# A change to a kernel

A Trainium2 kernel in raw Bass. Each change is traced through the code before it is run; then its result is given, and at the end why.

## The inputs

From the reference program:

~~~python
D_MODEL = 1024
BATCH = 1
SEQ = 1024
DEPTH = 1
MEM_LEN = 256
RW_HEADS = 8
RW_HEAD_DIM = 64
RW_WIDTH = RW_HEADS * RW_HEAD_DIM
DECAY_LORA = 64
AAA_LORA = 64
GATE_LORA = 128
RW_COLS = 3 * RW_WIDTH + DECAY_LORA + AAA_LORA + GATE_LORA
GN_EPS = 64e-5
ML_HEADS = 4
ML_HEAD_DIM = 128
ML_WIDTH = ML_HEADS * ML_HEAD_DIM
ML_CONV = 4
ML_CHUNK = 64
ML_COLS = 4 * ML_WIDTH + 2 * ML_HEADS
ML_NORM_EPS = 1e-6
IN_COLS = RW_COLS + ML_COLS + 2 * D_MODEL
D_FF = 2816
FFN_HALF = 0.5
XA_HEADS = 4
XA_HEAD_DIM = D_MODEL // XA_HEADS
NORM_EPS = 1e-5
kernel_name = "hybrid_rwkv7_mlstm_macaron_memxattn"
~~~

The reference program's inputs, by name, type and shape:

~~~text
x: float32 [1, 1024, 1024]
mem: float32 [1, 256, 1024]
ffn1_norm: float32 [1, 1024]
ffn1_w_gate: float32 [1, 1024, 2816]
ffn1_w_up: float32 [1, 1024, 2816]
ffn1_w_down: float32 [1, 2816, 1024]
mix_norm: float32 [1, 1024]
w_in: float32 [1, 1024, 5896]
rw_mu: float32 [1, 1792]
rw_w0: float32 [1, 512]
rw_w2: float32 [1, 64, 512]
rw_a0: float32 [1, 512]
rw_a2: float32 [1, 64, 512]
rw_g2: float32 [1, 128, 512]
rw_k_k: float32 [1, 512]
rw_k_a: float32 [1, 512]
rw_r_k: float32 [1, 8, 64]
rw_gn_w: float32 [1, 512]
rw_gn_b: float32 [1, 512]
ml_conv_w: float32 [1, 4, 1024]
ml_conv_b: float32 [1, 1024]
ml_i_b: float32 [1, 4]
ml_f_b: float32 [1, 4]
ml_norm: float32 [1, 512]
w_up_rw: float32 [1, 512, 1024]
w_up_ml: float32 [1, 512, 1024]
w_out: float32 [1, 1024, 1024]
xa_norm: float32 [1, 1024]
mem_norm: float32 [1, 1024]
xa_wq: float32 [1, 1024, 1024]
xa_wkv: float32 [1, 1024, 2048]
xa_wo: float32 [1, 1024, 1024]
ffn2_norm: float32 [1, 1024]
ffn2_w_gate: float32 [1, 1024, 2816]
ffn2_w_up: float32 [1, 1024, 2816]
ffn2_w_down: float32 [1, 2816, 1024]
final_norm: float32 [1024]
~~~

## The kernel

This version passes the check below. Parts that the changes do not touch are left out, as marked.

~~~python
from contextlib import ExitStack, nullcontext
import numpy as np
import concourse.bass as bass
from concourse import mybir
P = 128
D = 1024
T = 1024
KD = D // P
HALF = 512
NHALF = T // HALF
MEM = 256
FF = 2816
FFC = FF // P
FF_PARTS = (8, 8, 6)
SEG = 128
NSEG = T // SEG
NH = 8
HD = 64
RC = 4
MH = 4
XH = 4
RW_UNITS = 14
ML_UNITS = 16
GATES = 2 * KD
FILLS = GATES * NHALF
FILL_AT = (5, 8, 11, 14, 16, 19, 22, 25, 28)
PLAIN = 2
HROWS = 2 * KD + 1
# ... lines 29 to 58 left out
class Steps:
    def __init__(self, sem, names):
        self.sem, self.names, self.n = sem, names, len(names)
        self.where = {name: k + 1 for k, name in enumerate(names)}
        self.next = 0
        assert len(self.where) == self.n
    def sig(self, name):
        assert self.names[self.next % self.n] == name, (name, self.names[self.next % self.n])
# ... lines 67 to 91 left out
def layer_kernel(nc, a, out):
    ctx = ExitStack()
    sems = {}
    def sem(name):
        if name not in sems:
            sems[name] = ctx.enter_context(nc.semaphore(name))
        return sems[name]
# ... lines 99 to 101 left out
    zrw_d = dram("zrw_d", [RW_UNITS, P, T])
    zml_d = dram("zml_d", [ML_UNITS, P, T])
    gates_d = dram("gates_d", [2, KD, P, T])
    gw_d = dram("gw_d", [GATES, P, 2 * KD * P])
    h_d = dram("h_d", [NHALF, P, HROWS * HALF])
# ... lines 107 to 111 left out
    def place(group, after, name, shape, dt=F32):
# ... lines 113 to 115 left out
        assert top[group] <= end, (group, name, top[group] - end)
# ... lines 117 to 133 left out
    s1 = nc.alloc_sbuf_tensor_at("s1", [P, T], F32, offset=edge - 4096)
    nrx = nc.alloc_sbuf_tensor_at("nrx", [P, T], F32, offset=edge - 12288)
    assert top["ffn"] <= edge - 12288, top["ffn"] - edge
    nsq = nc.alloc_sbuf_tensor_at("nsq", [P, 2, T], F32, offset=edge - 8192)
    def inside(first, byte, name, shape, dt=F32):
        at = top[first] + byte
        assert at + int(np.prod(shape[1:])) * 4 <= edge
# ... lines 141 to 147 left out
    assert dead + 2 * ROW <= base + 4 * NCONST
# ... lines 149 to 152 left out
    zs = place("mix", "small", "zs", [P, RW_UNITS, SEG])
# ... lines 154 to 187 left out
    assert graw_at + 2 * ROW <= top["x"] + ROW + 64
    ifr, brow, grow = (nc.alloc_sbuf_tensor_at(n, [MH, T], F32, offset=top["x"] + (k + 2) * ROW + 64)
                       for k, n in enumerate(("ifr", "brow", "grow")))
    assert top["x"] + 5 * ROW + 64 <= top["mix"]
# ... lines 192 to 195 left out
    top["fill"] = top["mix"]
    hq = place("fill", None, "hq", [P, HROWS, HALF], F32R)
    gw = place("fill", None, "gw", [P, 2, 2, KD * P], F32R)
    ev = place("fill", None, "ev", [P, 2, HALF])
    graw = nc.alloc_sbuf_tensor_at("graw", [P, 2, KD * P], F32, offset=graw_at)
    assert top["fill"] <= edge, top["fill"] - edge
# ... lines 202 to 208 left out
    def in_h(byte, name, shape, dt=F32):
        assert byte + int(np.prod(shape[1:])) * 4 <= 2 * KD * ROW
# ... lines 211 to 222 left out
    assert top["x"] + (2 * KD - 2) * KD * P * 4 <= top["ffn"]
# ... lines 224 to 227 left out
    G = [nc.alloc_psum_tensor(f"G{n}", [P, NHALF, HALF], F32) for n in range(4)]
    def flat(ap):
        return ap.rearrange("p a b -> p (a b)")
    def con(col, n=P, rows=P):
        return cst[0:rows, col:col + n]
# ... lines 233 to 245 left out
    xr_in = sem("xr_in")
    zero_made = sem("zero_made")
    pool_ready = sem("pool_ready")
    raw_in = [sem("raw_in0"), sem("raw_in1")]
    kv_in = [sem(f"kv_in{n}") for n in range(2 * KD - 2)]
    hi_made = sem("hi_made")
    split_made = sem("split_made")
    unit_used = sem("unit_used")
    act_free = sem("act_free")
    dve_free = sem("dve_free")
    phase_end = sem("phase_end")
    dve_seq = sem("dve_seq")
    act_seq = sem("act_seq")
    a_hi = sem("a_hi")
    a_lo = sem("a_lo")
    norm_sum = sem("norm_sum")
    norm_ms = sem("norm_ms")
    norm_r = sem("norm_r")
    z_out = [sem("z_out0"), sem("z_out1")]
    silu_made = sem("silu_made")
    nrm_made = sem("nrm_made")
    h_out = sem("h_out")
    rows_out = sem("rows_out")
    graw_in = [sem("graw_in0"), sem("graw_in1")]
    gate_split = sem("gate_split")
# ... lines 271 to 276 stand in the diff
    zo_in = sem("zo_in")
    rows_made = sem("rows_made")
    gtoks_pe, gtoks_made = sem("gtoks_pe"), sem("gtoks_made")
    store = sem("store")
    nsq_act = Steps(sem("nsq_act"), ["sq0", "sq1"])
    nsq_dve = Steps(sem("nsq_dve"), ["add0", "add1"])
    nh_act = Steps(sem("nh_act"), ["c0", "c1"])
    nh_dve = Steps(sem("nh_dve"), ["l0", "l1"])
    mh_act = Steps(sem("mh_act"), ["c0", "c1"])
    mh_dve = Steps(sem("mh_dve"), ["h0", "h1", "l0", "l1"])
    rp_dve = Steps(sem("rp_dve"), [f"{x}{r}" for r in range(2) for x in "sdm"])
    cv_dve = Steps(sem("cv_dve"), [f"{x}{r}" for r in range(2) for x in ("s", "t0", "t1", "t2", "t3")])
    gt_dve = sem("gt_dve")
    y_in = [sem(f"y_in{n}") for n in range(KD)]
    y_hi, y_lo = sem("y_hi"), sem("y_lo")
    sg_in = [sem("sg_in0"), sem("sg_in1")]
    mg_act = Steps(sem("mg_act"), ["s0", "h0", "s1", "h1"])
    mg_dve = Steps(sem("mg_dve"), ["p0", "q0", "mo0", "l0", "p1", "q1", "mo1", "l1"])
    l_pe, l_act, l_pool = (Steps(sem(n), x) for n, x in (("l_pe", L_PE), ("l_act", L_ACT), ("l_pool", L_POOL)))
    f_pe, f_act, f_dve, f_pool = (Steps(sem(n), x) for n, x in (
        ("f_pe", F_PE), ("f_act", F_ACT), ("f_dve", F_DVE), ("f_pool", F_POOL)))
    b_pe, b_act, b_dve, b_pool = (Steps(sem(n), x) for n, x in (
        ("b_pe", B_PE), ("b_act", B_ACT), ("b_dve", B_DVE), ("b_pool", B_POOL)))
    m_pe, m_act, m_dve, m_pool = (Steps(sem(n), x) for n, x in (
        ("m_pe", M_PE), ("m_act", M_ACT), ("m_dve", M_DVE), ("m_pool", M_POOL)))
# ... lines 302 to 311 left out
    for f in (1, 2):
        if f == 2:
            stream += [(["rw_in"], PLAIN, 8, 0), (["rw_in"], RW_UNITS - PLAIN, 8, PLAIN), (["ml_in"], 2 * MH, 8, 0),
                       (["if_in"], 1, 8, 0), (["ml_in"], MH, 8, 2 * MH), (["ml_in"], MH, 8, 3 * MH), (["up"], KD, 8, 0), (["w_out"], KD, 8, 0), (["wq"], KD, 8, 0),
                       (["wkv"], 2 * KD, 8, 0), (["wo"], KD, 8, 0)]
        first = 0
        for part, c_ in enumerate(FF_PARTS):
            stream.append(([f"wg{f}", f"wu{f}"], c_, 8, first))
            stream.append(([f"wd{f}_{part}"], KD, c_, 0))
            first += c_
    def runs():
        u = 0
        for names, n, tiles, first in stream:
            yield names, n, tiles, first, u
            u += n * len(names)
    staged = {("rw_in", PLAIN): 0, ("ml_in", 2 * MH): RW_UNITS - PLAIN}
    assert RW_UNITS - PLAIN + MH == GATES
# ... lines 329 to 334 left out
        def advance(self, unit=0, act=0, dve=0, a=0, z=0, norm=0, norms=0):
# ... lines 336 to 353 left out
        return eng.Fori(0, n) if n > 1 else nullcontext(0)
    def pipelined(eng, iteration, ahead=None):
        if ahead:
            ahead(0)
            iteration(0, True, False)
            with eng.Fori(1, NSEG - 1) as i:
                iteration(i, True, True)
            iteration(NSEG - 1, True, True, more=False)
        else:
            iteration(0, True, False)
            with eng.Fori(1, NSEG) as i:
                iteration(i, True, True)
        iteration(NSEG, False, True)
    def bank_act(n):
        return G[n % 2]
    def bank_dve(n):
        return G[2 + n % 2]
    @block.sync
    def _(sp):
        def segment(ap, i):
            return ap.rearrange("u p t -> p u t")[:, :, bass.ds(i * SEG, SEG)]
        def decays(i):
            for n, dst in enumerate((argb, Eb, nmb)):
                src = rows_d[n][:, bass.ds(i * SEG, SEG)].partition_broadcast(P)
                sp.dma_start(dst[:], src).then_inc(bc_in, 16)
# ... lines 379 to 384 stand in the diff
            sp.wait_ge(fill_made, f + 1)
            if f + 2 < FILLS:
                gate_weights(f + 2)
        def fill_store(f):
            sp.wait_ge(ev_made, f + 2)
            if f + 1 == GATES:
                tokens(1)
            h = f // GATES
            sp.dma_start(gates_u[f % GATES][:, h * HALF:(h + 1) * HALF], ev[:, f % 2]).then_inc(ev_out[f % 2], 16)
        def segment_io(i):
            more = i < NSEG - 1
            for f in segment_fills(i):
                fill_weights(f)
                fill_store(f)
                if f == FILL_AT[i] and more:
                    sp.wait_ge(*f_dve.at("Mu", i))
                    sp.dma_start(zs[:], segment(zrw_d, i + 1)).then_inc(zs_in, 16)
                    sp.wait_ge(*m_dve.at("qe", i))
                    sp.dma_start(zm[:, 0:3 * MH], segment(zml_d[0:3 * MH], i + 1)).then_inc(zm_in, 16)
            sp.wait_ge(*m_pool.at("y3", i))
            sp.dma_start(segment(y_d[0:RC], i), myo[:]).then_inc(ym_out, 16)
            if more:
                decays(i + 1)
                sp.dma_start(zm[:, 3 * MH:], segment(zml_d[3 * MH:], i + 1)).then_inc(zo_in, 16)
        def mixers_io():
            for k in range(2):
                sp.wait_ge(gw_out[k], (GATES // 2 + 1) * 16)
# ... lines 412 to 423 stand in the diff
            for f in range(FILL_AT[NSEG], FILLS - 2):
                fill_weights(f)
                fill_store(f)
            sp.wait_ge(phase_end, 3 * MIX_DONE)
        for k in range(2):
            sp.sem_inc(gw_out[k], 16)
            sp.sem_inc(ev_out[k], 16)
        for names, n, tiles, first, u0 in runs():
            w, m = tiles * P, len(names)
            def load(k, name, idx, u):
                sp.wait_ge(split_made, u + (credit - 1))
                sp.dma_start(raw[:, k, 0:w], a[name][idx]).then_inc(raw_in[k], 16)
            def store_split(k, g):
                sp.wait_ge(gate_split, g * 2 + 6)
                sp.dma_start(gw_d[g], gw[:, k].rearrange("p s c -> p (s c)").bitcast(F32)).then_inc(gw_out[k], 16)
            if names == ["up"]:
# ... lines 440 to 446 stand in the diff
                sp.wait_ge(unit_used, u0 + credit)
                for u in range(2, n):
                    sp.dma_start(rawkv[:, u - 2, :], a["wkv"][u]).then_inc(kv_in[u - 2], 16)
                continue
            stage = staged.get((names[0], first))
            rounds = 1 if m % 2 == 0 or n == 1 else 2
            def body(i, peeled):
                for r in range(rounds):
                    for j, name in enumerate(names):
                        o = r * m + j
                        load((u0 + o) % 2, name, i * rounds + (r + first), i * (rounds * m) + (u0 + o))
                    if stage is not None:
                        g = i * rounds + (r + stage)
                        if peeled and r == 0:
                            sp.wait_ge(nrm_made, 1)
                            sp.wait_ge(store, KD * 16)
                        sp.wait_ge(gate_split, g * 2 + 2)
                        sp.dma_start(graw[:, r], a["gates_in"][g]).then_inc(graw_in[r], 16)
                        if not (peeled and r == 0):
                            store_split(1 - r, g - 1)
            if stage == 0 or names == ["up"]:
                body(0, True)
                if names == ["up"]:
                    for f in range(FILLS - 2, FILLS):
                        fill_store(f)
                with sp.Fori(1, n // rounds) as i:
                    body(i, False)
            else:
                with loop(sp, n // rounds) as i:
                    body(i, False)
            if stage:
                store_split(1, GATES - 1)
    @block.gpsimd
    def _(pool):
# ... lines 481 to 493 left out
        def iteration(i, front, back, more=True):
# ... lines 495 to 504 left out
            if back:
# ... lines 506 to 515 left out
            if back:
# ... lines 517 to 526 left out
            for n in range(1, LEVELS):
# ... lines 528 to 532 left out
                if n == 3 and back:
# ... lines 534 to 553 left out
        for names, n, tiles, first, u0 in runs():
            w, total = tiles * P, n * len(names)
            if names == ["wkv"]:
                aside = len(kv_in) // 2
                pool.wait_ge(split_made, u0 + n + credit)
                continue
# ... lines 560 to 576 left out
            stage = staged.get((names[0], first))
            rounds = 2 if total > 1 else 1
            with loop(pool, total // rounds) as i:
                for r in range(rounds):
                    u = u0 + r
# ... lines 582 to 585 left out
    def _(pe):
# ... lines 587 to 595 left out
        def product(bank, k, tiles, hi, lo, chunk_ready=None):
            if chunk_ready:
                for n, t in enumerate(tiles):
                    chunk_ready(t)
                    for h in range(NHALF):
                        cols = slice(h * HALF, (h + 1) * HALF)
                        last = tile3(bank[:, h, :], k, t, hi[:, n, cols], lo[:, n, cols], n == 0, n == len(tiles) - 1)
                return last
            for h in range(NHALF):
                cols = slice(h * HALF, (h + 1) * HALF)
                for n, t in enumerate(tiles):
                    last = tile3(bank[:, h, :], k, t, hi[:, n, cols], lo[:, n, cols], n == 0, n == len(tiles) - 1)
# ... lines 608 to 614 left out
        def pairs(n, first, body):
            if first:
# ... lines 617 to 622 left out
        def gemm(n, by, tiles=8, hi=hhi, lo=hlo, chunk_ready=None, after_first=None):
            count = c.act if by == "act" else c.dve
            def body(i, first):
                for r in range(min(n, 2)):
# ... lines 627 to 629 left out
                    product(bank, (c.unit + r) % 2, range(tiles), hi, lo,
                            chunk_ready if first and r == 0 else None).then_inc(unit_used, 1)
                    if first and r == 0 and after_first:
# ... lines 633 to 635 left out
        def norm(acc, width):
# ... lines 637 to 641 left out
            cols = min(width, HALF)
            for h in range(width // cols):
                last = nc.tensor.matmul(bank_dve(c.dve)[:, h, 0:cols], con(C_ONES), acc[:, h * cols:(h + 1) * cols],
# ... lines 645 to 649 left out
        def ffn(nt):
            for part, n in enumerate(FF_PARTS):
                def body(i, first):
                    for r in range(2):
                        act_bank(i * 2 + (c.act + r))
                        unit_ready(i * 4 + (c.unit + 2 * r))
                        product(bank_act(c.act + r), (c.unit + 2 * r) % 2, range(KD), hhi, hlo,
                                norm_chunk if first and r == 0 else None).then_inc(unit_used, 1)
                        if first and r == 0:
                            norm(nt, T)
                            c.norm += 4
                        dve_bank(i * 2 + (c.dve + r))
                        unit_ready(i * 4 + (c.unit + 2 * r + 1))
                        product(bank_dve(c.dve + r), (c.unit + 2 * r + 1) % 2, range(KD), hhi,
                                hlo).then_inc(unit_used, 1)
                pairs(n, part == 0, body)
                c.advance(unit=2 * n, act=n, dve=n, a=n)
                def activation_chunk(t):
                    pe.wait_ge(a_lo, c.a + 2 - n + t)
                gemm(KD, "dve", tiles=n, hi=ahi, lo=alo, chunk_ready=activation_chunk)
        def ahead(i):
            pe.wait_ge(*f_dve.at("Q", i - 1))
            pe.wait_ge(*l_act.at("ad", i))
            for r in range(RC):
                nc.tensor.matmul(G[1][:, 0, r * P:(r + 1) * P], loraw[0:HD, 0, r * P:(r + 1) * P], lora[0:HD, :],
                                 start=True, stop=True)
                last = nc.tensor.matmul(G[1][:, 1, r * P:(r + 1) * P], loraw[HD:P, 0, r * P:(r + 1) * P],
                                        lora[HD:P, :], start=True, stop=True)
            last.then_inc(*l_pe.sig("lora"))
        made = [0]
        def fill(n):
            for _ in range(n):
                f, at = divmod(made[0], 3 * KD)
# ... lines 683 to 689 stand in the diff
                                        hq[:, t + (way == 1) * KD, :], start=at == 0, stop=at == 3 * KD - 1)
                if at == 3 * KD - 1:
                    last.then_inc(fill_made, 1)
                made[0] += 1
        unit = 3 * KD
        early = dict(s1=3, s2=2, s3=5, s4=4, s5=4, s6=6)
# ... lines 696 to 705 stand in the diff
            g0, g1, g2, m0, m1 = G[0], G[1], G[2], G[3][:, 0, :], G[3][:, 1, :]
            heads = [(e * RC + r, e, r, slice(e * HD, (e + 1) * HD)) for r in range(RC) for e in range(2)]
            def turn(dst, src):
                for r in range(RC):
                    last = nc.tensor.transpose(dst[:, r * P:(r + 1) * P], src[:, r, :], con(C_ID))
                return last
            def gram(left, right, dst):
                for n, e, r, rows in heads:
                    last = nc.tensor.matmul(dst[:, e, r * P:(r + 1) * P], left[rows, r, :], right[rows, r, :],
                                            start=True, stop=True)
                return last
            def eight(dst, left, right):
                for n in range(NH):
                    last = nc.tensor.matmul(flat(dst[:])[:, n * P:(n + 1) * P], left[:, n, :], right[:, n, :],
                                            start=True, stop=True)
                return last
            def gates(slot):
                fill(slots[min(i, NSEG)].get(slot, 0))
            if front:
                gates("s1")
                pe.wait_ge(*f_act.at("Zc", i - 1))
                pe.wait_ge(*l_pool.at("sq", i))
                nc.tensor.matmul(g0[:, 0, :], con(C_HONES), flat(ksq[:]), start=True, stop=True).then_inc(*F.sig("ss"))
                gates("s2")
            if back:
                pe.wait_ge(*f_act.at("gev", j))
                for n, e, r, rows in heads:
                    nc.tensor.matmul(g2[:, e, r * HD:(r + 1) * HD], Uf[:, n, :], Zm[:, n, :], start=r == 0, stop=False,
                                     skip_group_check=True)
                for n, e, r, rows in heads:
                    last = nc.tensor.matmul(g2[:, e, r * HD:(r + 1) * HD], W1m[rows, r, :], S0s[rows, r, :],
                                            start=False, stop=r == RC - 1, skip_group_check=True)
                last.then_inc(*B.sig("U"))
            gates("s3" if front else "x1")
            if back:
                pe.wait_ge(*b_act.at("Un", j))
                for n, e, r, rows in heads:
                    nc.tensor.matmul(g2[rows, e, r * P:(r + 1) * P], vtok[:, r, rows], Mv[:, n, :], start=r == 0,
                                     stop=False, skip_group_check=True)
                for n, e, r, rows in heads:
                    nc.tensor.matmul(g2[rows, e, r * P:(r + 1) * P], Un[:, n, :], Mu[:, n, :], start=False,
                                     stop=False, skip_group_check=True)
                for n, e, r, rows in heads:
                    last = nc.tensor.matmul(g2[rows, e, r * P:(r + 1) * P], S0s[rows, r, :], rho[rows, r, :],
# ... lines 750 to 753 left out
                for n, e, r, rows in heads:
                    nc.tensor.matmul(g1[rows, 1, r * HD:(r + 1) * HD], ktok[:, r, rows], vtok[:, r, rows],
                                     start=r == 0, stop=False, skip_group_check=True)
                for n, e, r, rows in heads:
                    last = nc.tensor.matmul(g1[rows, 1, r * HD:(r + 1) * HD], btok[:, r, rows], Un[:, n, :],
                                            start=False, stop=r == RC - 1, skip_group_check=True)
                last.then_inc(*B.sig("dS"))
            if front:
# ... lines 762 to 765 left out
                gates("s4")
# ... lines 767 to 773 left out
                gates("s5")
# ... lines 775 to 785 left out
            if back:
# ... lines 787 to 795 left out
            if back:
# ... lines 797 to 806 left out
            gates("s6")
# ... lines 808 to 869 left out
            for n, e, r, rows in heads:
                last = nc.tensor.matmul(g2[rows, 1, r * P:(r + 1) * P], atok[:, r, rows], Uf[:, n, :],
                                        start=True, stop=True)
            last.then_inc(*F.sig("Wst"))
            for n, e, r, rows in heads:
                last = nc.tensor.matmul(g0[:, 0, n * HD:(n + 1) * HD], Bm[:, n, :], vtok[:, r, rows],
# ... lines 876 to 888 left out
        def merge():
            def output_chunk(t):
                pe.wait_ge(y_lo, t + 1)
            def half(i, r, n, first):
# ... lines 893 to 899 left out
                last = product(bank, (c.unit + r) % 2, range(n * RC, (n + 1) * RC),
                               yhi[:, n * RC:(n + 1) * RC, :], ylo[:, n * RC:(n + 1) * RC, :],
                               output_chunk if first and r == 0 else None)
                if n == 1:
                    last.then_inc(unit_used, 1)
            def body(i, first):
                for r, n in ((0, 0), (1, 0), (0, 1), (1, 1)) if first else ((0, 0), (0, 1), (1, 0), (1, 1)):
                    half(i, r, n, first)
            pairs(KD, True, body)
            c.advance(unit=KD, act=KD, dve=KD)
        def keys_values():
# ... lines 911 to 919 left out
            with pe.Fori(0, KD // 4) as i:
                for r in range(2):
                    act_bank(i * 2 + (c.act + r))
                    for h in range(2):
                        unit_ready(i * 4 + (c.unit + 2 * r + h))
                        k = (c.unit + h) % 2
                        for m in range(2):
                            rows, dst = slice(m * P, (m + 1) * P), bank_act(c.act + r)[:, m, 0:2 * P]
                            for n in range(KD // 2):
                                t, cols = h * (KD // 2) + n, slice(n * 2 * P, (n + 1) * 2 * P)
                                nc.tensor.matmul(dst, memhi[:, t, rows], whi[:, k, cols], start=t == 0, stop=False)
                                nc.tensor.matmul(dst, memhi[:, t, rows], wlo[:, k, cols], start=False, stop=False)
                                last = nc.tensor.matmul(dst, memlo[:, t, rows], whi[:, k, cols], start=False,
# ... lines 933 to 935 left out
        def attend(i, front, back):
            g0, g1, g2, g3 = G
            j = i - 1
            if back:
# ... lines 940 to 947 left out
                pe.wait_ge(*xp_act.at("q", i))
                for h in range(XH):
                    for n in range(2):
                        last = nc.tensor.matmul(flat(g0[:])[:, h * MEM:(h + 1) * MEM], qs[:, 2 * h + n, :],
                                                kTx[:, 2 * h + n, :], start=n == 0, stop=n == 1)
                last.then_inc(*xp_pe.sig("S"))
            if back:
                pe.wait_ge(*xo_act.at("pt", j))
                pe.wait_ge(*xo_dve.at("lo", j - 1))
                for n in range(KD):
                    for m in range(2):
                        last = nc.tensor.matmul(flat(g2[:])[:, n * P:(n + 1) * P], vx[:, m, n * P:(n + 1) * P],
                                                pxt[:, n // 2, m, :], start=m == 0, stop=m == 1)
                last.then_inc(*xo_pe.sig("O"))
        ffn(nt_a[:])
        gemm(RW_UNITS, "act", chunk_ready=norm_chunk, after_first=lambda: norm(nt_a[:], T))
        c.norm += 4
        gemm(2 * MH, "act")
        gemm(1, "act")
        gemm(2 * MH, "act")
        act_bank(c.act)
        pe.wait_ge(rows_made, 1)
        for n in range(NSEG):
            last = nc.tensor.matmul(bank_act(c.act)[:, 0, n * MH:(n + 1) * MH], grow[:, n * SEG:(n + 1) * SEG],
                                    cst[0:MH, C_ID:C_ID + MH], start=True, stop=True)
# ... lines 973 to 979 stand in the diff
            iteration(i, True, i > 0, more=i < NSEG - 1)
        iteration(NSEG, False, True)
        assert made[0] == FILLS * unit
        meet(pe, c)
        merge()
        def merged_chunk(t):
            pe.wait_ge(*mg_dve.at(f"l{t % 2}", t // 2))
        gemm(KD, "dve", chunk_ready=merged_chunk)
        gemm(4, "act", hi=ahi, lo=alo, chunk_ready=norm_chunk, after_first=lambda: norm(nt_b[:], T))
        c.norm += 4
        norm(memr[:, 2, :], MEM)
        gemm(KD - 4, "act", hi=ahi, lo=alo)
        pe.wait_ge(*mh_dve.at("l1", 3))
        keys_values()
        barrier(pe, c)
        pipelined(pe, attend)
        barrier(pe, c)
        gemm(KD, "dve", hi=ahi, lo=alo)
        ffn(nt_b[:])
        norm(nt_b[:], T)
    @block.scalar
    def _(act):
        c = Count()
        act.sem_inc(act_free, credit)
        for s in (*z_out, silu_made, yr_out, ym_out):
# ... lines 1005 to 1008 left out
        def park_tokens():
            act.wait_ge(*nh_dve.at("l1", c.norm - 1))
            for q in range(NHALF):
                for n, src in enumerate((hhi, hlo)):
                    dst = h_d[q][:, n * KD * HALF:(n + 1) * KD * HALF].rearrange("p (k t) -> p k t", k=KD)
                    act.dma_start(dst, src[:, :, q * HALF:(q + 1) * HALF].bitcast(F32)).then_inc(h_out, 16)
            act.wait_ge(nrm_made, 1)
            act.dma_start(h_d[:, :, 2 * KD * HALF:].rearrange("q p t -> p q t"),
# ... lines 1017 to 1055 left out
        def ffn(gain, hi, nms, park=False):
            norm_root(nms, nrx[:])
            for n in FF_PARTS:
                with loop(act, n // 2) as i:
                    for r in range(2):
# ... lines 1061 to 1063 left out
                        activation(ahi[:, i * 2 + r, :], s1[:], ACT.Copy).then_inc(a_hi, 1)
# ... lines 1065 to 1068 left out
        def store_z(dst, r, turn):
            act.dma_start(dst, po[:, r, :]).then_inc(z_out[r], 16)
        def po_free(r, turn):
            act.wait_ge(z_out[r], (turn + 1) * 16)
        def project_rw():
            with act.Fori(0, RW_UNITS // 2) as i:
# ... lines 1075 to 1077 left out
            c.advance(unit=RW_UNITS, act=RW_UNITS, z=RW_UNITS // 2)
        def project_ml():
# ... lines 1080 to 1087 left out
            c.advance(unit=1, act=1)
            act.wait_ge(act_free, c.act + credit)
            act.dma_start(ifr[:], ifs[0:MH, :]).then_inc(x_in, 16)
            act.dma_start(grow[:], ifs[MH:2 * MH, :]).then_inc(x_in, 16)
            for i in range(MH // 2):
                for r in range(2):
                    act.wait_ge(act_free, i * 2 + (c.act + r + 1 + credit))
                    store_z(zml_d[i * 2 + (2 * MH + r)], r, 0)
                if i == 0:
                    mlstm_rows()
            c.advance(unit=MH, act=MH, z=MH // 2)
            with act.Fori(0, MH // 2) as i:
                for r in range(2):
                    act.wait_ge(act_free, i * 2 + (c.act + r + 1 + credit))
                    activation(po[:, r, :], po[:, r, :], ACT.Sigmoid).then_inc(silu_made, 1)
                    act.wait_ge(silu_made, i * 2 + (2 * MH + r + 1 + 16))
                    store_z(zml_d[i * 2 + (3 * MH + r)], r, 0)
            c.advance(unit=MH, act=MH, z=MH // 2)
            act.wait_ge(rows_made, 1)
            for n, row in enumerate((arow, erow, mrow)):
                act.dma_start(rows_d[n], row[:]).then_inc(rows_out, 16)
            act.wait_ge(gtoks_pe, 1)
            activation(gtoks[:], bank_act(c.act)[:, 0, 0:NSEG * MH], ACT.Copy).then_inc(gtoks_made, 1)
            act.sem_inc(act_free, 1)
            c.act += 1
# ... lines 1113 to 1118 stand in the diff
            act.wait_ge(*b_pool.at("y4", j))
            act.dma_start(y_d[RC:KD].rearrange("r p t -> p r t")[:, :, bass.ds(j * SEG, SEG)], yo[:]).then_inc(yr_out, 16)
        def ahead_gate(i):
            activation(gsig[:], zs[:, 13, :], ACT.Tanh, scale=0.5).then_inc(*l_act.sig("gt"))
        def ahead(i, gate=True):
            act.wait_ge(zs_in, i * 16 + 16)
            activation(lora[0:HD, :], zs[0:HD, 12, :], ACT.Tanh).then_inc(*l_act.sig("th"))
            activation(lora[HD:P, :], zs[HD:P, 12, :], ACT.Copy).then_inc(*l_act.sig("ad"))
            act.wait_ge(*l_pe.at("lora", i))
            for r in range(RC):
                last = activation(dec[:, r, 1:DEC], G[1][:, 0, r * P:(r + 1) * P], ACT.Tanh, scale=0.5,
                                  bias=hw0[:, r:r + 1])
            last.then_inc(*l_act.sig("tw"))
            for r in range(RC):
                last = activation(ga[:, r, :], G[1][:, 1, r * P:(r + 1) * P], ACT.Tanh, scale=0.5,
                                  bias=hw0[:, RC + r:RC + r + 1])
            last.then_inc(*l_act.sig("ta"))
            if gate:
                ahead_gate(i)
        def iteration(i, front, back, more=True):
            F, B, M = f_act, b_act, m_act
            j = i - 1
            g0, g1, g2, m0, m1 = G[0], G[1], G[2], G[3][:, 0, :], G[3][:, 1, :]
            if front:
                log_exp_tables()
# ... lines 1144 to 1152 left out
            if back:
# ... lines 1154 to 1158 left out
                for e in range(2):
                    rows = slice(e * HD, (e + 1) * HD)
                    activation(flat(Ys[rows]), g2[rows, e, :], ACT.Copy).then_inc(*B.sig(f"Y{e}"))
# ... lines 1162 to 1180 left out
            if back:
# ... lines 1182 to 1212 left out
            if back:
# ... lines 1214 to 1233 left out
        def merge():
            def load_gates(i, r):
                act.wait_ge(ev_out[r], (i + (FILLS - KD) // 2 + 2) * 16)
                for n in range(2):
                    act.dma_start(sg[:, r, n, :], gates_d[1 - n, i * 2 + r]).then_inc(sg_in[r], 16)
            act.wait_ge(ev_made, FILLS + 1)
# ... lines 1240 to 1277 left out
        def attend(i, front, back):
# ... lines 1279 to 1283 left out
            if back:
                act.wait_ge(*xo_pe.at("T", j))
                activation(pxt[:].rearrange("p h m t -> p (h m t)"), flat(g1[:]), ACT.Copy).then_inc(*xo_act.sig("pt"))
            if front:
                act.wait_ge(*xp_dve.at("nmx", i))
                for h in range(XH):
                    last = activation(sx[:, h, :], flat(g0[:])[:, h * MEM:(h + 1) * MEM], ACT.Exp, scale=XA_SCALE,
                                      bias=mx[:, XH + h:XH + h + 1], accum_out=mx[:, 2 * XH + h:2 * XH + h + 1])
                last.then_inc(*xp_act.sig("e"))
            if back:
                act.wait_ge(*xo_pe.at("O", j))
                activation(ahi[:, :, bass.ds(j * SEG, SEG)], flat(g2[:]).rearrange("p (k t) -> p k t", k=KD),
                           ACT.Copy).then_inc(*xo_act.sig("hi"))
        act.dma_start(vec[:], a["vecs"]).then_inc(vec_in, 16)
        for k in range(KD):
            act.dma_start(xT[:, k, :], a["x"][:, k, :]).then_inc(xc_in[k], 16)
        for dst, src in const_loads:
            act.dma_start(dst, src).then_inc(consts_in, 16)
        act.wait_ge(vec_in, 16)
        def x_loaded(k):
            act.wait_ge(xc_in[k], 16)
        split_chunks("ffn1_norm", hhi, x_loaded)
        ffn("mix_norm", hhi, nms_a[:], park=True)
        norm_root(nms_a[:], nrm[:])
        park_tokens()
        project_rw()
        project_ml()
        barrier(act, c)
# ... lines 1312 to 1317 stand in the diff
        barrier(act, c)
        split_load(y_d, yhi)
        merge()
        act.wait_ge(unit_used, c.unit + credit)
        for k in range(KD):
            act.dma_start(xT[:, k, :], x_park[:, k, :]).then_inc(xc_in[k], 16)
        residual("xa_norm", ahi)
        norm_root(nms_b[:], nrx[:])
        act.wait_ge(nr_made, 1)
        act.dma_start(memx[:], a["mem"]).then_inc(x_in, 16)
        act.wait_ge(x_in, 5 * 16)
        mem_norm()
        c.advance(unit=KD, act=KD)
        for u in range(2):
            key_weights(u)
        act.wait_ge(act_free, c.act + credit)
        keys_values()
        barrier(act, c)
        pipelined(act, attend)
        barrier(act, c)
        residual("ffn2_norm", hhi)
        ffn(None, None, nms_b[:])
        norm_root(nms_b[:], nrx[:])
        for k in range(KD):
            act.wait_ge(dve_seq, FINAL_SEQ + k + 1)
# ... lines 1343 to 1345 left out
    def _(dve):
# ... lines 1347 to 1421 left out
        def ffn(gain, hi, lo, nt, nms):
            norm_root(T, nms, nrx[:], nt)
            for n in FF_PARTS:
                with loop(dve, n // 2) as i:
                    for r in range(2):
# ... lines 1427 to 1434 left out
                        tt(s1[:], s0[:], flat(bank_dve(c.dve + r)[:]), ALU.mult).then_inc(dve_free, 1)
                        dve.wait_ge(a_hi, i * 2 + (c.a + r + 1))
                        tt(alo[:, i * 2 + r, :], s1[:], ahi[:, i * 2 + r, :].bitcast(F32),
# ... lines 1438 to 1444 left out
        def project_rw():
            with dve.Fori(0, RW_UNITS // 2) as i:
                for r in range(2):
# ... lines 1448 to 1454 left out
                    dve.wait_ge(z_out[r], (i + 1) * 16)
                    stt(po[:, r, :], pd[:, r, :], vec[:, bass.ds(i * 2 + (VCOL["rw_mu"] + r), 1)], stg[:, r, 3:3 + T],
                        ALU.mult, ALU.add).then_inc(*rp_dve.sig(f"m{r}"))
            c.advance(unit=RW_UNITS, act=RW_UNITS, z=RW_UNITS // 2)
# ... lines 1459 to 1479 left out
        def project_values(n):
            with loop(dve, n) as i:
                for r in range(2):
                    output_ready(i * 2 + (c.unit + r))
                    dve.wait_ge(z_out[r], (i + (c.z + 1)) * 16)
# ... lines 1485 to 1493 left out
        def empty_fill(f):
            dve.wait_ge(fill_made, f + 1)
            dve.wait_ge(ev_out[f % 2], (f // 2 + 1) * 16)
            tt(ev[:, f % 2], G[3][:, 1, :], hq[:, 2 * KD].bitcast(F32), ALU.mult).then_inc(ev_made, 1)
        def iteration(i, front, back):
# ... lines 1499 to 1510 left out
            def output_norm():
                dve.wait_ge(*b_act.at("rsv", j))
                newton(B, ("g1", "g2", "g3"), yrs, yve, ynw, j)
                tt(Ys[:], Ys[:], yrs[:], ALU.mult).then_inc(*B.sig("y1"))
            def gate_half(n):
                if front and n < len(segment_fills(i)):
                    empty_fill(FILL_AT[i] + n)
            if front:
                dve.wait_ge(*l_act.at("tw", i))
                ts(dec[:, :, 1:DEC], dec[:, :, 1:DEC], 1.0, None, ALU.add).then_inc(*F.sig("dec"))
                dve.wait_ge(*F.at("dec", i))
                nc.vector.tensor_tensor_scan(flat(cum[:]), con(C_RST, RC * DEC), flat(dec[:]), 0.0, ALU.mult,
                                             ALU.add).then_inc(*F.sig("scan"))
                dve.wait_ge(*F.at("scan", i))
                ts(hend[:], cum[:, :, DEC - 1:DEC], 0.5, None, ALU.mult).then_inc(*F.sig("hend"))
                dve.wait_ge(*F.at("hend", i))
                tt(dec[:], cum[:], hend[:].to_broadcast([P, RC, DEC]), ALU.subtract).then_inc(*F.sig("cc"))
                dve.wait_ge(*l_act.at("gt", i))
                ts(gsig[:], gsig[:], 0.5, 0.5, ALU.mult, ALU.add).then_inc(*F.sig("gs"))
                dve.wait_ge(*l_act.at("ta", i))
                ts(ga[:], ga[:], 0.5, 0.5, ALU.mult, ALU.add).then_inc(*F.sig("av"))
                dve.wait_ge(*F.at("av", i))
                stt(gu[:], ga[:], -1.0, vbc("rw_k_a", SEG), ALU.add, ALU.mult).then_inc(*F.sig("gu"))
                dve.wait_ge(*F.at("gu", i))
# ... lines 1535 to 1541 stand in the diff
                dve.wait_ge(*f_act.at("rinv", i))
                newton(F, ("n1", "n2", "rin"), rinv, ssc, nw, i)
                tt(kk[:], kk[:], rinv[:], ALU.mult).then_inc(*F.sig("kk"))
                dve.wait_ge(*F.at("kk", i))
                tt(kka[:], kk[:], ga[:], ALU.mult).then_inc(*F.sig("kka"))
                dve.wait_ge(*f_act.at("Pi", i))
                tt(alpha[:], kk[:], Pp[:, :, 0:SEG], ALU.mult).then_inc(*F.sig("alpha"))
# ... lines 1549 to 1555 stand in the diff
                dve.wait_ge(*B.at("dS", j))
                tt(St[:], St[:], pend[:].to_broadcast([P, RC, HD]), ALU.mult).then_inc(*B.sig("S"))
            if front:
                dve.wait_ge(*f_pe.at("bonus", i))
                dve.wait_ge(*b_pool.at("bvb", j))
                tt(bv[:], three(g0[:, 1, :]), zs[:, 8:12, :], ALU.mult).then_inc(*F.sig("bv"))
                dve.wait_ge(bc_in, i * 48 + 48)
                tt(argb[:], argb[:], copies(C_ADD, MH), ALU.add).then_inc(*M.sig("arg"))
            if back:
                dve.wait_ge(*b_pe.at("mean", j))
                stt(flat(Ys[:]), g2[:, 0, :], -1.0 / HD, flat(Ys[:]), ALU.mult, ALU.add).then_inc(*B.sig("yc"))
            if not front:
                empty_fill(FILL_AT[NSEG])
                output_variance()
                output_norm()
                return
            dve.wait_ge(*f_pe.at("A", i))
            tt(pend[:], Pp[:, :, DEC - 1:DEC], con(C_ONES, 1).unsqueeze(1).to_broadcast([P, RC, 1]),
               ALU.mult).then_inc(*F.sig("pend"))
            gram("A", Am, g1, C_LOW)
            dve.wait_ge(*F.at("A", i))
            tt(AL[:, 0], Am[:], copies(C_LEV), ALU.mult).then_inc(*F.sig("am0"))
            if back:
                output_variance()
            dve.wait_ge(*m_act.at("D", i))
            dve.wait_ge(*m_pe.at("S", i))
            stt(flat(Pb[:]), m0, ML_SCALE, flat(Db[:]), ALU.mult, ALU.mult).then_inc(*M.sig("P"))
            gate_half(0)
            gram("Mu", Mu, g0, C_UPEQ)
            dve.wait_ge(*f_pe.at("am0T", i))
            tt(Ur[:], copies(C_ID), three(flat(g1[:])), ALU.subtract).then_inc(*F.sig("U0"))
            dve.wait_ge(*f_pe.at("B", i))
            stt(flat(qe[:]), zm[:, 0:MH, :].rearrange("p h t -> p (h t)"), ML_SCALE, flat(Eb[:]), ALU.mult,
                ALU.mult).then_inc(*M.sig("qe"))
            gram("B", Bm, g0, C_UP)
            for n in range(1, LEVELS):
# ... lines 1592 to 1602 left out
                if n == 1:
# ... lines 1604 to 1607 left out
                    if back:
# ... lines 1609 to 1630 left out
        def mlstm_rows():
            assert c.seq == ROWS_SEQ, c.seq
# ... lines 1633 to 1639 left out
        def mlstm_decays():
            for n in range(NSEG):
                cols = slice(n * SEG, (n + 1) * SEG)
                step(nc.vector.tensor_tensor_scan(arow[:, cols], con(C_ONES, P, MH), brow[:, cols], 0.0, ALU.mult,
# ... lines 1644 to 1672 left out
        def attend(i, front, back):
# ... lines 1674 to 1687 left out
            if back:
                dve.wait_ge(*xo_act.at("hi", j))
                cols = bass.ds(j * SEG, SEG)
                tt(alo[:, :, cols], flat(g2[:]).rearrange("p (k t) -> p k t", k=KD), ahi[:, :, cols].bitcast(F32),
# ... lines 1692 to 1695 left out
            dve.wait_ge(xc_in[k], 16)
        def x_reloaded(k):
            dve.wait_ge(xc_in[k], 2 * 16)
        split_chunks("ffn1_norm", hhi, hlo, nt_a[:], x_loaded)
        ffn("mix_norm", hhi, hlo, nt_a[:], nms_a[:])
        norm_root(T, nms_a[:], nrm[:], nt_a[:])
        dve.sem_inc(nrm_made, 1)
        dve.wait_ge(store, KD * 16)
        for r in range(2):
            step(nc.vector.memset(stg[:, r, 0:3], 0.0))
        project_rw()
        project_ml()
        project_values(1)
        mlstm_rows()
        project_values(1)
        mlstm_decays()
        dve.sem_inc(rows_made, 1)
        project_values(MH - 2)
        c.act += 1
        barrier(dve, c)
        step(nc.vector.tensor_copy(idr[:], con(C_ID)))
        for m in (Am, Bm, Mv, Mu):
            step(nc.vector.memset(m[:], 0.0))
        empty_fill(0)
        for m in (St, dec, CN):
# ... lines 1721 to 1727 stand in the diff
        arrive(dve, c)
        for f in range(FILL_AT[NSEG] + 1, FILLS):
            empty_fill(f)
        split_load(yhi, ylo)
        merge()
        residual(1.0, "xa_norm", ahi, alo, nt_b[:], x_reloaded)
        norm_root(T, nms_b[:], nrx[:], nt_b[:])
        step(nc.vector.memset(memr[:, 2, :], 0.0))
        dve.sem_inc(nr_made, 1)
        def queries(first, n):
            for k in range(first, first + n):
                output_ready(c.unit)
                tt(qT[:, k, :], flat(bank_act(c.act)[:]), nrx[:], ALU.mult).then_inc(act_free, 1)
                c.advance(unit=1, act=1)
        queries(0, 2)
        dve.wait_ge(x_in, 5 * 16)
        mem_squares()
        queries(2, 2)
        mem_norm()
        queries(4, 3)
        def key_weights(u):
            k, at = (first_kv + u) % 2, first_kv + u
            dve.wait_ge(hi_made, at + (credit + 1))
            src = raw[:, k, :] if u < 2 else rawkv[:, u - 2, :]
# ... lines 1752 to 1757 left out
        c.advance(unit=2 * KD, act=KD + KD // 2)
# ... lines 1759 to 1764 left out
        assert c.seq == FINAL_SEQ, c.seq
# ... lines 1766 to 1787 left out
def kernel(**inputs):
# ... lines 1789 to 1794 left out
    def cols(v):
# ... lines 1796 to 1806 left out
    rw, mlc = RW_UNITS * P, ML_UNITS * P
# ... lines 1808 to 1818 left out
    values = wkv[:, D:].reshape(2, KD // 2, P, KD // 2, 2 * P).transpose(3, 0, 2, 1, 4).reshape(KD, P, KD * P)
    arrays["wkv"] = np.ascontiguousarray(np.concatenate([units(wkv[:, :D]), values], axis=0))
# ... lines 1821 to 1829 left out
    arrays["vecs"] = np.ascontiguousarray(np.concatenate([cols(vecs[n].reshape(-1)) for n, _ in VECS], axis=1))
# ... lines 1831 to 1838 left out
~~~

## The check

Each version is built for the chip and then run in the instruction-level simulator with its race detector on. The run must end, and the outputs must be finite and agree with the reference within bounds. A version can fail by a data race, a semaphore race, a deadlock, NaN or inf, wrong values, a read of memory that it has not written, or a refusal by the build. The simulator fills memory that was never written with NaN and refuses most reads of bytes that still belong to an earlier tile.

## Change 1, to the kernel above

~~~diff
--- before.py
+++ after.py
@@ -271,6 +271,7 @@
     gw_out = [sem("gw_out0"), sem("gw_out1")]
     gw_in = [sem("gw_in0"), sem("gw_in1")]
     hq_in = sem("hq_in")
+    hq_part = [sem(f"hq_part{q}") for q in range(MH)]
     fill_made, ev_made = sem("fill_made"), sem("ev_made")
     ev_out = [sem("ev_out0"), sem("ev_out1")]
     bc_in = sem("bc_in")
@@ -379,6 +380,10 @@
         def gate_weights(f):
             k = f % 2
             sp.dma_start(gw[:, k].rearrange("p s c -> p (s c)").bitcast(F32), gw_d[f % GATES]).then_inc(gw_in[k], 16)
+        def tokens_part(q):
+            rows = slice(q * HROWS // MH, (q + 1) * HROWS // MH)
+            cols = slice(rows.start * HALF, rows.stop * HALF)
+            sp.dma_start(hq[:, rows, :].rearrange("p n t -> p (n t)").bitcast(F32), h_d[0][:, cols]).then_inc(hq_part[q], 16)
         def tokens(h):
             sp.dma_start(hq[:].rearrange("p n t -> p (n t)").bitcast(F32), h_d[h]).then_inc(hq_in, 16)
         def fill_weights(f):
@@ -412,12 +417,17 @@
                 gate_weights(k)
             sp.wait_ge(phase_end, 3 * MIX_FREE)
             sp.dma_start(zs[:], segment(zrw_d, 0)).then_inc(zs_in, 16)
+            for f in range(2):
+                fill_weights(f)
             sp.wait_ge(rows_out, 3 * 16)
             decays(0)
+            for r in range(2):
+                sp.wait_ge(z_out[r], (RW_UNITS // 2 + 2 * MH + 1) * 16)
             sp.dma_start(zm[:, 0:3 * MH], segment(zml_d[0:3 * MH], 0)).then_inc(zm_in, 16)
             sp.dma_start(zm[:, 3 * MH:], segment(zml_d[3 * MH:], 0)).then_inc(zo_in, 16)
             for f in range(FILL_AT[0]):
-                fill_weights(f)
+                if f >= 2:
+                    fill_weights(f)
                 fill_store(f)
             for i in range(NSEG):
                 segment_io(i)
@@ -440,7 +450,10 @@
                 mixers_io()
             if names == ["ml_in"] and first == 3 * MH:
                 sp.wait_ge(h_out, (2 * NHALF + 1) * 16)
-                tokens(0)
+                for u in range(n):
+                    load((u0 + u) % 2, names[0], first + u, u0 + u)
+                    tokens_part(u)
+                continue
             if names == ["wkv"]:
                 for u in range(2):
                     load((u0 + u) % 2, "wkv", u, u0 + u)
@@ -683,7 +696,11 @@
                 t, way = divmod(at, 3)
                 k = f % 2
                 if at == 0:
-                    pe.wait_ge(hq_in, (f // GATES + 1) * 16)
+                    if f == 0:
+                        for q in range(MH):
+                            pe.wait_ge(hq_part[q], 16)
+                    if f == GATES:
+                        pe.wait_ge(hq_in, 16)
                     pe.wait_ge(gw_in[k], (f // 2 + 1) * 16)
                     pe.wait_ge(ev_made, f + 1)
                 last = nc.tensor.matmul(G[3][:, 1, :], gw[:, k, way == 2, t * P:(t + 1) * P],
@@ -696,10 +713,10 @@
         middle = dict(s7=5, a1=6, b1=4, b2=4, b3=5)
         late = dict(a4=4, b4=5, a5=3, b5=4, a6=2, b6=4, F=2)
         slots = [{**early, **middle, **late} for _ in range(NSEG)]
-        slots[0] = {**slots[0], "s1": unit, "s2": unit, "s3": 0, "s4": 6, "s5": 8, "s6": 10}
+        slots[0] = {**slots[0], "s1": unit, "s2": unit, "s3": unit, "s4": 6, "s5": 8, "s6": 10}
         slots[GATES // 4 - 1] = {**early, **middle}
         slots += [dict(x1=6, x2=6, x3=12, x4=3 * unit)]
-        assert sum(sum(x.values()) for x in slots) + 3 * unit == FILLS * unit
+        assert sum(sum(x.values()) for x in slots) + 2 * unit == FILLS * unit
         def iteration(i, front, back, more=True):
             F, B, M = f_pe, b_pe, m_pe
             j = i - 1
@@ -973,7 +990,7 @@
         last.then_inc(gtoks_pe, 1)
         c.act += 1
         arrive(pe, c)
-        fill(3 * unit)
+        fill(2 * unit)
         barrier(pe, c)
         ahead(0)
         for i in range(NSEG):
@@ -1113,6 +1130,8 @@
             act.wait_ge(gtoks_made, 1)
             act.wait_ge(rows_out, 3 * 16)
             act.wait_ge(h_out, (2 * NHALF + 1) * 16)
+            assert c.z == RW_UNITS // 2 + 2 * MH
+        def values_stored():
             for r in range(2):
                 act.wait_ge(z_out[r], (c.z + 1) * 16)
         def store_output(j):
@@ -1312,6 +1331,7 @@
         act.dma_start(loraw[:, 0, :], a["lora_wa"]).then_inc(x_in, 16)
         act.dma_start(loraw[:, 1, :], a["lora_g"]).then_inc(x_in, 16)
         act.wait_ge(x_in, 4 * 16)
+        values_stored()
         barrier(act, c)
         pipelined(act, iteration, ahead)
         act.wait_ge(ym_out, (NSEG + 1) * 16)
@@ -1535,7 +1555,7 @@
                 stt(flat(kmod[:]), flat(gu[:]), 1.0, zs[:, 4:8, :].rearrange("p r t -> p (r t)"), ALU.add,
                     ALU.mult).then_inc(*F.sig("kmod"))
                 if not back:
-                    empty_fill(3)
+                    empty_fill(2)
                 dve.wait_ge(*f_pe.at("ss", i))
                 ts(flat(ssc[:]), g0[:, 0, :], 1e-24, None, ALU.max).then_inc(*F.sig("ssc"))
             if front:
@@ -1549,7 +1569,8 @@
                 dve.wait_ge(*F.at("kka", i))
                 tt(beta[:], kka[:], Pi[:, :, 1:DEC], ALU.mult).then_inc(*F.sig("beta"))
                 if not back:
-                    empty_fill(4)
+                    for f in (3, 4):
+                        empty_fill(f)
             if back:
                 dve.wait_ge(*b_pe.at("dS", j))
                 tt(St[:], S0s[:], g1[:, 1, 0:RC * HD].rearrange("p (r v) -> p r v", r=RC), ALU.add).then_inc(*B.sig("dS"))
@@ -1721,7 +1742,6 @@
             step(nc.vector.memset(m[:], 0.0))
         empty_fill(1)
         barrier(dve, c)
-        empty_fill(2)
         for i in range(NSEG):
             iteration(i, True, i > 0)
         iteration(NSEG, False, True)
~~~

### Trace

1. The hunks, in order.
 - Semaphores: four new ones, `hq_part[0..3]`.
 - SP helper: `tokens_part(q)`, a row slice of `hq` from `h_d[0]`.
 - SP `mixers_io`: `fill_weights(0)` and `(1)` move ahead of `decays(0)`; `z_out` waits are added before the `zm` load.
 - SP stream, last `ml_in` run: four unrolled loads, each followed by one token part, then `continue`.
 - PE `fill`: fill 0 waits the four parts; fill 16 waits `hq_in` at 16.
 - PE slots: slot 0 `s3` goes from 0 to `unit`; the count before the barrier falls from 3 to 2 (assert, and the `fill` call).
 - ACT: the final `z_out` waits become `values_stored()`, called after the `loraw` loads and before the second barrier.
 - DVE: fills 2, 3 and 4 are emptied at later places; `empty_fill(2)` after the barrier goes. Bank `G[3][:,1]`, buffer `ev`, semaphores `ev_made`, `fill_made`.

2. Token slices. `HROWS` is 17, so q = 0..3 gives rows 0-4, 4-8, 8-12, 12-17. `cols` is rows times 512: 0-2048, 2048-4096, 4096-6144, 6144-8704. The last equals `HROWS * HALF`, so `hq` is covered once, with no overlap. Each part has its own semaphore, so the shared-semaphore hazard the Trainium skill describes on its DMA page (two DMAs in flight filling one count) does not arise.

3. Is anything read before a part lands? PE waits all four at `f == 0`. DVE reads `hq[:, 2 * KD]` in `empty_fill(0)` behind `fill_made >= 1`, raised by the last matmul of fill 0. Source bytes: `sp.wait_ge(h_out, (2 * NHALF + 1) * 16)` remains ahead of all parts and counts the five parking DMAs. The writes to `hq` start no earlier than the old `tokens(0)`, so no earlier user of that space is newly exposed.

4. The later `hq_in` count. `tokens(1)` is now its only printed producer and posts 16, once, in `fill_store(15)` after `ev_made >= 17`. PE waits 16 at `f == GATES` = 16. The former threshold was 32, because `tokens(0)` supplied the first 16. The ledger closes.

5. The unrolled stream run. For `ml_in` with `first` = 12, n = 4 and m = 1. The old body had `rounds` = 2 and two trips: k = (u0+o)%2, index i*2+r+12, unit i*2+u0+o. The new loads are k = (u0+u)%2 (the same parity), index 12+u, unit u0+u, for u = 0..3. `staged` holds keys with `first` 2 and 8 only, so no staging is skipped by `continue`. There are four parts for four semaphores. The same four loads result.

6. Fill ledger. Before: 3 before the barrier and 2 in `s1`, `s2`. After: 2 before, and 3 in `s1`, `s2`, `s3`. Slot 0 gains one unit (its `s3` was 0) and the assert loses one, so `FILLS * unit` holds. `s4`, `s5` and `s6` still begin fill 5. At the end of segment 0 all later numbering is unchanged.

7. Can PE and DVE lock in segment 0? Fill f needs `ev_made >= f+1`, meaning `empty_fill(f-1)`. The wait in `fill_store(f)` for f+2 implies a starting credit of one.
 - `s1`, fill 2: needs 3, given by `empty_fill(1)` before the barrier.
 - PE then does `ss`, after `l_pool` "sq" 0.
 - `s2`, fill 3: needs 4, from `empty_fill(2)` after `kmod`. `kmod` rests on `tw`, `gt`, `ta`, from `ahead(0)`, already issued. `empty_fill(2)` needs `fill_made >= 3`, met in `s1`.
 - `s3`, fill 4: needs 5, from `empty_fill(3)` after `beta`. DVE before that waits `ss` (before `s2`), `rinv`, `Pi`. `rinv` follows the DVE `ssc`; the ACT lines for it and `Pi` are left out, and no printed wait ties them to PE work behind `s3`.
 - `empty_fill(4)` needs `fill_made >= 5`. PE reaches that in `s3` once `empty_fill(3)` is done.
 - `s4`, fill 5: needs 6, from `empty_fill(4)`.
 No printed cycle exists.

8. Same-bank use. Fill 4 writes `G[3][:, 1, :]` only after `empty_fill(3)` has read it, and DVE reads it again only on `fill_made` 5. The other work around `s3` uses G[0] to G[2] and `G[3][:, 0, :]`, which is another bank; `s3` already carries five fill matmuls in steady segments. Engine overlap on this bank is excluded by the two semaphores.

9. Weights and `ev` slots. SP `fill_weights(0)` waits `fill_made` 1 and loads gate 2 into slot 0; `fill_weights(1)` waits 2 and loads gate 3 into slot 1. Both fills are issued by PE before its barrier, and of DVE's emptyings fill 1 needs only `empty_fill(0)`. Then f = 2: `fill_made` 3 (PE `s1`) loads gate 4, and `fill_store(2)` waits `ev_made` 4. Fill 4 needs `gw_in[0] >= 48`: the third slot-0 load, just made. For `empty_fill(2)`, `ev_out[0] >= 32` is the credit 16 plus `fill_store(0)`. That store sits behind `rows_out`, `z_out` and the `zm` issue, none of which needs DVE's `empty_fill(2)`. `empty_fill(3)` needs `ev_out[1] >= 32` from store 1. No slot is overwritten: each load follows completion of the fill that used it.

10. The SP `z_out` threshold. It is (7 + 8 + 1) * 16 = 256. Per r, stores number 7 for rw and 8 for ml (4 + 2 + 2), plus one credit, which makes 256. The new assert `c.z == RW_UNITS // 2 + 2 * MH` states the same 15. So `zml_d` is complete before `zm` reads it, since the issuing engine waits on the full count. `zs` reads `zrw_d` before this wait: the rw stores were completed by DVE's later `z_out` waits, and `phase_end` follows DVE.

11. Who else leaned on the moved ACT wait? It also showed that the last stores had finished reading `po`. After the first barrier only the last pair (zml units 14, 15) can be in flight. Meanwhile SP writes `zs`, `argb`, `Eb`, `nmb`, ACT writes `loraw`, and DVE runs its setup memsets. Does any of these overlay `po`? The placement of `po` and of most mix tiles is left out. `assert dead + 2 * ROW <= base + 4 * NCONST` shows some two-row buffer in the constants, but it is unnamed. The printed lines show no overlap, so this stays an open risk rather than a finding. After the second barrier `values_stored()` has closed it.

12. ACT's second wait on `z_out` beside SP's: both are plain waits for the final count, nothing clears it and no later store posts, so no semaphore race arises.

13. Weighing. Token parts, fill counts, weights and `ev` slots all balance. The riskiest new access is the reuse of memory after the first barrier while the last `po` stores read; the DRAM side is closed by `sp.wait_ge(z_out[r], (RW_UNITS // 2 + 2 * MH + 1) * 16)`, while the SBUF side rests on left-out placements. If that failed it would be a data race. Nothing printed shows it, so a pass is forecast.

Verdict before the run: it passes the check (chance of passing: 66 in 100).

### Result

The version passed the check. It also gave the right result on a Trainium2 chip.

## Why change 1 passed

A near version deadlocked:

~~~text
DeadlockException: Deadlock detected!
simulate(): machine quiescent with 18 timeline(s) still parked — deadlock:
  Core 0: DVE waits for PE, PE waits for DVE.
  The program has branches, so an instruction said to be still to come may never run.
  Core 0: DVE is stuck at I-12908 (EventSemaphore, just before kernel.py:1581): f_pe (Sem200) is 35 and must be >= 36. PE I-4225 (Matmult, kernel.py:787) would add 1, but comes 7 instructions after I-4216, where PE is stuck; 270 more instructions would add to it.
[cut]
~~~

From that version to this one:

~~~diff
--- before.py
+++ after.py
@@ -1570,5 +1570,6 @@
                 tt(beta[:], kka[:], Pi[:, :, 1:DEC], ALU.mult).then_inc(*F.sig("beta"))
                 if not back:
-                    empty_fill(3)
+                    for f in (3, 4):
+                        empty_fill(f)
             if back:
                 dve.wait_ge(*b_pe.at("dS", j))
@@ -1582,6 +1583,4 @@
                 dve.wait_ge(bc_in, i * 48 + 48)
                 tt(argb[:], argb[:], copies(C_ADD, MH), ALU.add).then_inc(*M.sig("arg"))
-                if not back:
-                    empty_fill(4)
             if back:
                 dve.wait_ge(*b_pe.at("mean", j))
~~~

Segment 0 depends most on where DVE empties fill 4. PE runs fill 4 in `s3`, then starts fill 5 in `s4`, whose first matmul waits `pe.wait_ge(ev_made, f + 1)`, that is 6. With one starting credit, only `empty_fill(4)` supplies the sixth count. The passing version places it after `beta`, in `for f in (3, 4)`, before DVE reaches `dve.wait_ge(*f_pe.at("bonus", i))`. `empty_fill(3)` comes first and releases fill 4, so the wait for `fill_made` 5 inside `empty_fill(4)` can be met.

The near version kept `empty_fill(3)` there but put `empty_fill(4)` after `bv` and `arg`, behind the bonus wait. Its message has DVE short of one `f_pe` count, 35 against 36, at the instruction just before the `bc_in` wait. That instruction is the `bv` product, so the wait is the bonus one. PE is stuck 7 instructions before the matmul that would add the count. The message does not name PE's wait. It is likely fill 5's `ev_made` wait at the start of `s4`, since `s4` holds 6 fill matmuls.

The deciding rule comes from the code: an engine's in-order stream must not put the release of a bank behind a wait for work that the other engine issues after needing that bank.

The trace in hindsight. The forecast was right. Step 7 decided it: "`s4`, fill 5: needs 6, from `empty_fill(4)`". It did not name the `bonus` wait just below that call, the one the near version put first.

Step 1 is false in "fills 2, 3 and 4 are emptied at later places": `empty_fill(4)` stood after `beta` before the change and still does; only 2 and 3 moved.

Step 9 stopped at `empty_fill(3)`. `empty_fill(4)` needs `ev_out[0]` at 48: the credit, store 0 and store 2, and store 2 waits `ev_made` 4, from `empty_fill(2)`, so it closes.

Steps 7 and 11 rested on left-out lines (`rinv`, `Pi`, the placement of `po`). The simulator's pass settles both doubts for the simulator; the right result on the chip shows no harm in that run.

To carry over. When fills are moved between points of PE's stream, find for each fill the DVE emptying that its first matmul waits for, and check that DVE reaches it before any wait on a PE signal issued after that matmul.
